# Software-pipelining of the up-projection loop in the convolutional feed-forward: Silu, gT rounding and weight-split halves moved between trips on the Scalar and Vector engines

A Trainium2 kernel in raw Bass, reviewed for correctness before it was run.

## The reference

~~~python
import jax, jax.numpy as jnp
from jax import lax
import numpy as np
D_MODEL = 1024
BATCH = 1
SEQ = 256
DEPTH = 4
CHUNK = 64
N_MIXERS = 3
HEAD_DIM = 64
N_HEADS = D_MODEL // HEAD_DIM
FOX_BLOCK = 128
B_LEFT_CHUNKS = 8
REL_CLIP = 128
C_KV_HEADS = N_HEADS // 8
C_GROUP = N_HEADS // C_KV_HEADS
C_WINDOW = 128
C_LEFT_CHUNKS = C_WINDOW // CHUNK - 1
ROPE_THETA = 10000.0
D_FF = 2816
CONV_WIDTH = 3
PLE_DIM = 256
EPS = 1e-6
FORGET_BIAS = 4.0
N_A = (DEPTH + 2) // 3
N_B = (DEPTH + 1) // 3
N_C = DEPTH // 3
kernel_name = "hybrid_streaming_fox_relpos_swa_convffn"
def rms_norm(x, g):
    xf = x.astype(jnp.float32)
    y = xf * lax.rsqrt(jnp.mean(xf * xf, axis=-1, keepdims=True) + EPS)
    return (y * g.astype(jnp.float32)).astype(x.dtype)
def rope(x):
    S = x.shape[1]
    half = HEAD_DIM // 2
    inv = ROPE_THETA ** (-jnp.arange(half, dtype=jnp.float32) / half)
    ang = jnp.arange(S, dtype=jnp.float32)[:, None] * inv[None, :]
    cos = jnp.cos(ang)[None, :, None, :]
    sin = jnp.sin(ang)[None, :, None, :]
    xf = x.astype(jnp.float32)
    x1, x2 = xf[..., :half], xf[..., half:]
    return jnp.concatenate([x1 * cos - x2 * sin, x2 * cos + x1 * sin], axis=-1).astype(x.dtype)
def chunk_band(x, n_prev):
    B, S, H, Dh = x.shape
    nc = S // CHUNK
    xp = jnp.pad(x, ((0, 0), (n_prev * CHUNK, 0), (0, 0), (0, 0)))
    xc = xp.reshape(B, nc + n_prev, CHUNK, H, Dh)
    band = jnp.stack([xc[:, w:w + nc] for w in range(n_prev + 1)], axis=2)
    return band.reshape(B, nc, (n_prev + 1) * CHUNK, H, Dh)
def band_valid(nc, n_prev):
    c_idx = jnp.arange(nc)[:, None]
    w = jnp.arange((n_prev + 1) * CHUNK)[None, :] // CHUNK
    return c_idx - n_prev + w >= 0
def fox_mixer(h, w_in, b_f, qn, kn):
    B, S, D = h.shape
    proj = h @ w_in
    q = rms_norm(proj[..., :D].reshape(B, S, N_HEADS, HEAD_DIM), qn)
    k = rms_norm(proj[..., D:2 * D].reshape(B, S, N_HEADS, HEAD_DIM), kn)
    v = proj[..., 2 * D:3 * D].reshape(B, S, N_HEADS, HEAD_DIM)
    log_f = jax.nn.log_sigmoid((proj[..., 3 * D:] + b_f).astype(jnp.float32))
    cum = jnp.cumsum(log_f, axis=1).transpose(0, 2, 1)
    scale = HEAD_DIM ** -0.5
    outs = []
    for start in range(0, S, FOX_BLOCK):
        end = start + FOX_BLOCK
        s = jnp.einsum('bqhd,bkhd->bhqk', q[:, start:end], k[:, :end]).astype(jnp.float32) * scale
        s = s + cum[:, :, start:end, None] - cum[:, :, None, :end]
        mask = (start + jnp.arange(FOX_BLOCK))[:, None] >= jnp.arange(end)[None, :]
        s = jnp.where(mask, s, -jnp.inf)
        pr = jax.nn.softmax(s, axis=-1).astype(v.dtype)
        outs.append(jnp.einsum('bhqk,bkhd->bqhd', pr, v[:, :end]))
    return jnp.concatenate(outs, axis=1).reshape(B, S, D)
def chunk_relpos_mixer(h, w_in, rel_bias, qn, kn):
    B, S, D = h.shape
    nc = S // CHUNK
    L = (B_LEFT_CHUNKS + 1) * CHUNK
    proj = h @ w_in
    q = rms_norm(proj[..., :D].reshape(B, S, N_HEADS, HEAD_DIM), qn)
    k = rms_norm(proj[..., D:2 * D].reshape(B, S, N_HEADS, HEAD_DIM), kn)
    v = proj[..., 2 * D:].reshape(B, S, N_HEADS, HEAD_DIM)
    qc = q.reshape(B, nc, CHUNK, N_HEADS, HEAD_DIM)
    kb = chunk_band(k, B_LEFT_CHUNKS)
    vb = chunk_band(v, B_LEFT_CHUNKS)
    s = jnp.einsum('bcqhd,bckhd->bchqk', qc, kb).astype(jnp.float32) * (HEAD_DIM ** -0.5)
    rel = B_LEFT_CHUNKS * CHUNK + jnp.arange(CHUNK)[:, None] - jnp.arange(L)[None, :]
    idx = jnp.clip(rel, -REL_CLIP, REL_CLIP) + REL_CLIP
    bias = rel_bias[idx].astype(jnp.float32).transpose(2, 0, 1)
    s = s + bias[None, None]
    valid = band_valid(nc, B_LEFT_CHUNKS)
    s = jnp.where(valid[None, :, None, None, :], s, -jnp.inf)
    pr = jax.nn.softmax(s, axis=-1).astype(vb.dtype)
    return jnp.einsum('bchqk,bckhd->bcqhd', pr, vb).reshape(B, S, D)
def swa_sink_mixer(h, w_in, sinks, qn, kn):
    B, S, D = h.shape
    nc = S // CHUNK
    kvd = C_KV_HEADS * HEAD_DIM
    proj = h @ w_in
    q = rope(rms_norm(proj[..., :D].reshape(B, S, N_HEADS, HEAD_DIM), qn))
    k = rope(rms_norm(proj[..., D:D + kvd].reshape(B, S, C_KV_HEADS, HEAD_DIM), kn))
    v = proj[..., D + kvd:].reshape(B, S, C_KV_HEADS, HEAD_DIM)
    qc = q.reshape(B, nc, CHUNK, C_KV_HEADS, C_GROUP, HEAD_DIM)
    kb = chunk_band(k, C_LEFT_CHUNKS)
    vb = chunk_band(v, C_LEFT_CHUNKS)
    s = jnp.einsum('bcqngd,bcknd->bcngqk', qc, kb).astype(jnp.float32) * (HEAD_DIM ** -0.5)
    valid = band_valid(nc, C_LEFT_CHUNKS)
    s = jnp.where(valid[None, :, None, None, None, :], s, -jnp.inf)
    sink = jnp.broadcast_to(
        sinks.astype(jnp.float32).reshape(C_KV_HEADS, C_GROUP)[None, None, :, :, None, None],
        s.shape[:-1] + (1,))
    pr = jax.nn.softmax(jnp.concatenate([s, sink], axis=-1), axis=-1)[..., :-1].astype(vb.dtype)
    return jnp.einsum('bcngqk,bcknd->bcqngd', pr, vb).reshape(B, S, D)
def conv_ffn(h, w_up, conv_w, conv_b, w_down):
    u = h @ w_up
    u = lax.conv_general_dilated(
        u, conv_w[:, None, :], window_strides=(1,), padding=[(CONV_WIDTH - 1, 0)],
        dimension_numbers=('NWC', 'WIO', 'NWC'), feature_group_count=2 * D_FF) + conv_b
    gate, up = u[..., :D_FF], u[..., D_FF:]
    return (jax.nn.silu(gate) * up) @ w_down
def setup_inputs(seed: int = 0) -> dict:
    key = jax.random.key(seed)
    ks = jax.random.split(key, 24)
    f32 = jnp.float32
    D = D_MODEL
    nrm = lambda k, shape, s: jax.random.normal(k, shape, f32) * s
    gain = lambda k, shape: 1.0 + 0.05 * jax.random.normal(k, shape, f32)
    c_cols = D + 2 * C_KV_HEADS * HEAD_DIM
    return {
        "x": nrm(ks[0], (BATCH, SEQ, D), 1.0),
        "p": nrm(ks[1], (DEPTH, BATCH, SEQ, PLE_DIM), 1.0),
        "attn_norm": gain(ks[2], (DEPTH, D)),
        "w_in_a": nrm(ks[3], (N_A, D, 3 * D + N_HEADS), D ** -0.5),
        "b_f": FORGET_BIAS + 0.5 * jax.random.normal(ks[4], (N_A, N_HEADS), f32),
        "qn_a": gain(ks[5], (N_A, HEAD_DIM)),
        "kn_a": gain(ks[6], (N_A, HEAD_DIM)),
        "w_in_b": nrm(ks[7], (N_B, D, 3 * D), D ** -0.5),
        "rel_bias": nrm(ks[8], (N_B, 2 * REL_CLIP + 1, N_HEADS), 0.5),
        "qn_b": gain(ks[9], (N_B, HEAD_DIM)),
        "kn_b": gain(ks[10], (N_B, HEAD_DIM)),
        "w_in_c": nrm(ks[11], (N_C, D, c_cols), D ** -0.5),
        "sinks": nrm(ks[12], (N_C, N_HEADS), 0.5),
        "qn_c": gain(ks[13], (N_C, HEAD_DIM)),
        "kn_c": gain(ks[14], (N_C, HEAD_DIM)),
        "w_o": nrm(ks[15], (DEPTH, D, D), D ** -0.5),
        "ffn_norm": gain(ks[16], (DEPTH, D)),
        "w_up": nrm(ks[17], (DEPTH, D, 2 * D_FF), D ** -0.5),
        "conv_w": nrm(ks[18], (DEPTH, CONV_WIDTH, 2 * D_FF), CONV_WIDTH ** -0.5),
        "conv_b": nrm(ks[19], (DEPTH, 2 * D_FF), 0.01),
        "w_down": nrm(ks[20], (DEPTH, D_FF, D), D_FF ** -0.5),
        "ple_norm": gain(ks[21], (DEPTH, D)),
        "w_ple_gate": nrm(ks[22], (DEPTH, D, D), D ** -0.5),
        "w_ple_proj": nrm(ks[23], (DEPTH, PLE_DIM, D), PLE_DIM ** -0.5),
    }
def reference(x, p, attn_norm, w_in_a, b_f, qn_a, kn_a, w_in_b, rel_bias, qn_b, kn_b,
              w_in_c, sinks, qn_c, kn_c, w_o, ffn_norm, w_up, conv_w, conv_b, w_down,
              ple_norm, w_ple_gate, w_ple_proj):
    for i in range(DEPTH):
        m, j = i % N_MIXERS, i // N_MIXERS
        h = rms_norm(x, attn_norm[i])
        if m == 0:
            o = fox_mixer(h, w_in_a[j], b_f[j], qn_a[j], kn_a[j])
        elif m == 1:
            o = chunk_relpos_mixer(h, w_in_b[j], rel_bias[j], qn_b[j], kn_b[j])
        else:
            o = swa_sink_mixer(h, w_in_c[j], sinks[j], qn_c[j], kn_c[j])
        x = x + o @ w_o[i]
        x = x + conv_ffn(rms_norm(x, ffn_norm[i]), w_up[i], conv_w[i], conv_b[i], w_down[i])
        gate = jax.nn.sigmoid(rms_norm(x, ple_norm[i]) @ w_ple_gate[i])
        x = x + gate * (p[i] @ w_ple_proj[i])
    return x
_drawn_inputs = setup_inputs
def setup_inputs(seed=0):
    import zlib
    import numpy as np
    out = dict(_drawn_inputs(seed))
    spreads = {}
    factors = {'qn_a': 3.612,
     'kn_a': 4.14,
     'qn_b': 8.0,
     'kn_b': 8.0,
     'sinks': 8.0,
     'qn_c': 8.0,
     'kn_c': 8.0,
     'conv_b': 4.768,
     'ple_norm': 3.917}
    for name, (base, spread) in spreads.items():
        noise = np.random.default_rng([zlib.crc32(name.encode()), seed]).standard_normal(out[name].shape)
        drawn = base * np.exp(spread * noise) if base else spread * noise
        out[name] = __import__('jax').numpy.asarray(drawn.astype(out[name].dtype))
    for name, factor in factors.items():
        out[name] = (out[name] * factor).astype(out[name].dtype)
    return out
~~~

## The kernel before

This version passed the check below.

Parts that the change does not touch are left out, as marked.

~~~python
from contextlib import ExitStack
import concourse.bass as bass
from concourse import mybir
import numpy as np
F32 = mybir.dt.float32
F32R = mybir.dt.float32r
ALU = mybir.AluOpType
ACT = mybir.ActivationFunctionType
AX = mybir.AxisListType
P = 128
D = 1024
SEQ = 256
DEPTH = 4
TT = SEQ // P
KC = D // P
HEADS = 16
HD = 64
D_FF = 2816
FC = D_FF // P
PLE = 256
EPS = 1e-6
CHUNK = 64
BIG = 1.0e30
FOX, REL, SWA = 0, 1, 2
MIXER = [i % 3 for i in range(DEPTH)]
UNIT = 2048
HALF = UNIT // 2
RING = 4
RAW = 4
IN_UNITS = {FOX: 12, REL: 12, SWA: 5}
ROW_UNITS = 4
DOWN_UNITS = FC // 2
DOWN_TAIL = 3
FIRST_IN, FIRST_O, FIRST_PLE, FIRST_UP, FIRST_DOWN, FIRST_GATE = [], [], [], [], [], []
# ... lines 35 to 43 left out
UNITS = _u
BLOCKS = {
# ... lines 46 to 49 left out
SEQUENCE = {m: [(0, 0), (1, 0), (0, 1), (1, 1)] + [(i, t) for i in range(2, len(b)) for t in range(TT)]
            for m, b in BLOCKS.items()}
FIRST_BLOCK = [sum(len(BLOCKS[m]) for m in MIXER[:i]) for i in range(DEPTH)]
ITEMS = {m: [s for s in SEQUENCE[m] if b[s[0]][0] != "v"] for m, b in BLOCKS.items()}
VS = {m: [s for s in SEQUENCE[m] if "v" in b[s[0]][0]] for m, b in BLOCKS.items()}
FIRST_ITEM = [sum(len(ITEMS[m]) for m in MIXER[:i]) for i in range(DEPTH)]
FIRST_V = [sum(len(VS[m]) for m in MIXER[:i]) for i in range(DEPTH)]
C_MASKF, C_MASKW, C_MASKB, C_SEL, C_COS, C_SIN, C_END = np.cumsum([0, SEQ, SEQ, 64, HEADS, 64, 128]).tolist()
S_GAIN, S_SINK, S_END = np.cumsum([0, DEPTH * 2 * HD, HEADS]).tolist()
CUM_LO = 32
PAIRS = HEADS // 2
LAG = {FOX: 1, REL: 1, SWA: 2}
EARLY_PIECES = {FOX: 8, REL: 8, SWA: 3}
STEP_PIECES = {FOX: {0: (8, 9), 1: (10, 11), 2: (12,), 3: (13,), 4: (14,), 5: (15,)}, SWA: {0: (3,)}}
STEP_PIECES[REL] = STEP_PIECES[FOX]
ITEMS_AFTER_PIECE = {FOX: {1: (2,), 3: (3,), 6: (4,), 7: (5,)}, SWA: {0: (2,), 1: (3,)}}
ITEMS_AFTER_PIECE[REL] = ITEMS_AFTER_PIECE[FOX]
STEP_ITEMS = {FOX: {1: (6, 7)}, REL: {1: (6, 7)}, SWA: {2: (4,), 3: (5,)}}
RSTD_ORDER = {FOX: range(8), REL: range(8), SWA: (0, 2, 1, 3, 4, 5)}
STEP_O = {FOX: {6: ((0, 0),), 7: ((1, 0),), 8: ((0, 1), (1, 1))},
          SWA: {6: ((0, 0),), 8: ((1, 0), (0, 1)), 9: ((1, 1),), 10: ((2, 0),)}}
STEP_O[REL] = STEP_O[FOX]
O_TAIL = {FOX: ((2, 0), (2, 1), (3, 0), (3, 1)), SWA: ((2, 1), (3, 0), (3, 1))}
O_TAIL[REL] = O_TAIL[FOX]
BEFORE_STEP_V = {FOX: {2: (1,)}, REL: {2: (1,)}, SWA: {}}
STEP_V = {FOX: {1: (0,), 4: (2,), 5: (3,)}, SWA: {}}
STEP_V[REL] = STEP_V[FOX]
STEP_SPLITS = {FOX: {1: (16,), 2: (17, 18), 3: (19,), 4: (20,), 5: (21,), 6: (22,), 7: (23,)},
               SWA: {1: (8,), 2: (9,)}}
STEP_SPLITS[REL] = STEP_SPLITS[FOX]
LAST_UNIT = [u for L in range(DEPTH) for u in (FIRST_PLE[L] - 1, FIRST_GATE[L] - 1, FIRST_GATE[L] + ROW_UNITS - 1)]
# ... lines 81 to 86 left out
class Chain:
# ... lines 88 to 92 left out
    def wait(self):
        self.engine.wait_ge(self.sem, self.n)
def over_units(engine, first, count, body, peel=False):
    turns = count // RING
    def call(j, i):
# ... lines 98 to 109 left out
def trunk(nc, weights, x_in, p_in, gains, smalls, gainT_in, bf_in, conv, wf_in, rel_in, ident_in, consts_in, out):
    with ExitStack() as ctx:
        sb = lambda name, shape, dt=F32, c=ctx: c.enter_context(nc.sbuf_tensor(name, shape, dt))
        sem = lambda name: ctx.enter_context(nc.semaphore(name))
# ... lines 114 to 126 left out
        ctx.enter_context(nc.sbuf_tensor("pad", [P, 8], F32))
# ... lines 128 to 175 left out
        SC = {FOX: 4, REL: 4, SWA: 6}
# ... lines 177 to 182 left out
        psum = ctx.enter_context(nc.psum_tensor("bank", [P, 8, 512], F32))
# ... lines 184 to 319 left out
        def _(sp):
            for t in range(TT):
# ... lines 322 to 325 left out
                for g in range(t * 2, t * 2 + 2):
                    sp.dma_start(w_raw[:, g, :], weights[g]).then_inc(raw_landed[g], 16)
            turns = 2 * UNITS // RAW
            with sp.Fori(1, turns) as i:
                for j in range(RAW):
                    sp.wait_ge(lo_ready, i * RAW + (j - RAW + 1))
                    sp.dma_start(w_raw[:, j, :], weights[i * RAW + j]).then_inc(raw_landed[j], 16)
            for g in range(turns * RAW, 2 * UNITS):
                sp.wait_ge(lo_ready, g - RAW + 1)
                sp.dma_start(w_raw[:, g % RAW, :], weights[g]).then_inc(raw_landed[g % RAW], 16)
            for t in range(TT):
                for b in range(2):
# ... lines 338 to 343 left out
        def _(act):
            own = Chain(act, act_own)
            def split_hi(u, slot, half, first=False, halves=(0, 1)):
                for q in halves:
                    raw, loads = half(q)
                    act.wait_ge(raw_landed[raw], loads * 16)
                    if not first and q == halves[0]:
                        act.wait_ge(unit_used, u - (RING - 1))
                    nc.scalar.activation(w_hi[:, slot, q * HALF:(q + 1) * HALF], w_raw[:, raw, :], ACT.Copy).then_inc(hi_ready, 1)
            def split_next(u):
                if u + RING < UNITS:
                    split_hi(u + RING, u % RING, half_of(u + RING))
            def split_half(first, j):
                u = first + j // 2 + RING
                split_hi(u, u % RING, half_of(u), halves=(j % 2,))
            def later(half):
                return lambda q: (half(q)[0], half(q)[1] + 2 * RING // RAW)
            def split_looped(u, slot, half, k):
                split_hi(u + RING, slot, later(half))
            def square(n, t):
                for b in range(2):
# ... lines 365 to 372 left out
            def round_hT(n, t):
                for b in range(2):
                    act.wait_ge(tr_done, 4 * n + 2 * t + b + 1)
                    nc.scalar.activation(hT_hi[:, 4 * b:4 * b + 4, t * P:(t + 1) * P],
                                         row_bank(n, t, b)[:, :].rearrange("p (c s) -> p c s", c=4),
                                         ACT.Copy).then_inc(hT_hi_ready, 1)
            def sigmoids(L, t):
                for b in range(2):
                    wait_tile(act, 3 * L + 2, t, b)
                    nc.scalar.activation(tok[:, t, b * 512:(b + 1) * 512], acc[2 * t + b][:, :],
                                         ACT.Sigmoid).then_inc(sg_ready, 1)
            def norm(n, units, before=None, between=None):
                units = list(units)
                if before:
                    before(0)
                    split_half(units[0], 0)
                    square(n, 0)
                    split_half(units[0], 1)
                    split_next(units[1])
                else:
# ... lines 393 to 408 left out
            square(0, 0)
            split_hi(0, 0, half_of(0), first=True)
            round_hT(0, 0)
            square(0, 1)
            split_hi(1, 1, half_of(1), first=True)
            split_hi(2, 2, half_of(2), first=True)
            round_hT(0, 1)
            split_hi(3, 3, half_of(3), first=True)
            act.wait_ge(small_landed, 80)
            nc.scalar.activation(wf_hi[:], wf_raw[:], ACT.Copy).then_inc(wf_hi_ready, 1)
            nc.scalar.activation(nsink[:], sink, ACT.Copy, scale=-1.0).then_inc(sink_ready, 1)
            act.wait_ge(consts_landed, 16)
            nc.scalar.activation(sel[:], sel_raw, ACT.Copy).then_inc(sel_ready, 1)
            for L in range(DEPTH):
                m = MIXER[L]
                item0, v0 = FIRST_ITEM[L], FIRST_V[L]
                act.wait_ge(p_landed, 16 * (L + 1))
                nc.scalar.activation(p_hi[:], p_raw[:], ACT.Copy).then_inc(ps_hi, 1)
                def copy_items(*items):
                    for i in items:
# ... lines 429 to 432 left out
                        nc.scalar.activation(hi[:, c:c + k, t * P:(t + 1) * P],
                                             item_bank(m, i)[:, 0:k * P].rearrange("p (c s) -> p c s", c=k),
                                             ACT.Copy, scale=1.0 if m == SWA else item_gain(L, i)).then_inc(qkT_hi_ready, 1)
                def evacuate_item(i):
                    blk, t = ITEMS[m][i]
# ... lines 438 to 440 left out
                    if n >= 3:
                        act.wait_ge(qk_tr, n - 2)
                    nc.scalar.activation(qn[:, n % 3, 0:cols], src[:, 0:cols], ACT.Copy).then_inc(raw_ready, 1)
                    if n:
                        act.wait_ge(hsum_ready, n)
                    nc.scalar.activation(sq[:, 0:cols], src[:, 0:cols], ACT.Square, scale=HD ** -0.5).then_inc(sq_ready, 1)
                    if BLOCKS[m][blk][0] == "kv":
                        for twice in range(2):
                            ins = nc.scalar.activation(
                                v_hi[:, t, 0:256].rearrange("p (h c d) -> p h c d", c=2, d=HD)[:, :, twice, :],
                                src[:, P:2 * P].rearrange("p (h d) -> p h d", d=HD), ACT.Copy)
                        ins.then_inc(v_hi_ready, 1)
                def evacuate_v(j):
                    blk, t = VS[m][j]
                    c = BLOCKS[m][blk][1]
                    wait_block(act, L, blk, t)
                    nc.scalar.activation(v_hi[:, t, c * 512:(c + 1) * 512], in_bank(blk, t)[:, :], ACT.Copy).then_inc(v_hi_ready, 1)
                def gate_logs():
                    act.wait_ge(f_z, L // 3 + 1)
# ... lines 460 to 464 left out
                def round_cum():
                    act.wait_ge(cum_sum, L // 3 + 1)
                    act.wait_ge(cum_zero, 1)
                    nc.scalar.activation(cum[HD:HD + HEADS, :], fz[:], ACT.Copy)
                    nc.scalar.activation(cum[0:HEADS, :], fz[:], ACT.Copy).then_inc(cum_hi_ready, 1)
                if L == 0:
                    act.wait_ge(gainT_ready, 3)
# ... lines 472 to 521 left out
                def round_pT(h):
# ... lines 523 to 525 left out
                    if PAIRS * L + pair >= 2:
                        act.wait_ge(pv_done, PAIRS * L + pair - 1)
                    nc.scalar.activation(pT_hi[:, pair % 2, h % 2, :], pt_bank(h)[:, 0:3 * P], ACT.Copy).then_inc(pt_hi_ready, 1)
                def round_o(pair):
                    act.wait_ge(pv_done, PAIRS * L + pair + 1)
# ... lines 531 to 534 left out
                    for e in range(2):
                        r = slice(e * HD, (e + 1) * HD)
                        ins = nc.scalar.activation(hT_hi[r, pair, :], value_bank(pair)[r, e * SEQ:(e + 1) * SEQ], ACT.Copy)
                    ins.then_inc(o_hi_ready, 1)
                for s in range(PAIRS + LAG[m] + 2):
                    for j in BEFORE_STEP_V[m].get(s, ()):
                        evacuate_v(j)
                    if m == SWA:
                        if LAG[m] <= s < PAIRS + LAG[m]:
                            round_pT(2 * (s - LAG[m]))
                            round_pT(2 * (s - LAG[m]) + 1)
                        if s >= LAG[m] + 2:
                            round_o(s - LAG[m] - 2)
                        if s < PAIRS:
                            sink_exps(s)
                    if s < PAIRS:
                        exps(2 * s)
                        exps(2 * s + 1)
                    if m != SWA and s >= LAG[m] + 2:
                        round_o(s - LAG[m] - 2)
                    if m == SWA and s == 0:
                        evacuate_item(5)
                    for j in STEP_V[m].get(s, ()):
                        evacuate_v(j)
                    if m != SWA and LAG[m] <= s < PAIRS + LAG[m]:
                        round_pT(2 * (s - LAG[m]))
                        round_pT(2 * (s - LAG[m]) + 1)
                    copy_items(*STEP_ITEMS[m].get(s, ()))
                    for j in STEP_SPLITS[m].get(s, ()):
                        split_half(first, j)
                    if s == PAIRS + 1:
                        split_next(FIRST_O[L])
                n1 = 3 * L + 1
                split_next(FIRST_O[L] + 1)
                split_next(FIRST_O[L] + 2)
                square(n1, 0)
                square(n1, 1)
                act.wait_ge(ple_first, L + 1)
                for b in range(2):
                    nc.scalar.activation(pp[:, 0, b * 512:(b + 1) * 512], ple_banks[b][:, :], ACT.Copy).then_inc(pp_first, 1)
                round_hT(n1, 0)
                split_half(FIRST_O[L] + 3, 0)
                round_hT(n1, 1)
                split_half(FIRST_O[L] + 3, 1)
                split_next(FIRST_PLE[L])
                def up_unit(u, slot, half, k):
                    b = slot % 2
                    act.wait_ge(unit_used, u + 1)
                    if not isinstance(k, int) or FC * L + k >= 1:
                        act.wait_ge(up_sum, k + FC * L)
                    nc.scalar.activation(cross_c[:], up_banks(L, slot)[:, :, SEQ:2 * SEQ], ACT.Copy).then_inc(cross_out, 1)
                    split_hi(u + RING, slot, later(half), halves=(0,))
                    act.wait_ge(up_sum, k + (FC * L + 1))
                    c = conv_sb[:, L, k, :]
                    if not isinstance(k, int) or FC * L + k >= 2:
                        act.wait_ge(gT_ready, k + (FC * L - 1))
                    nc.scalar.activation(gate_c[:, b, :], both_c[:, 0, :], ACT.Identity,
                                         bias=c[:, 3:4], scale=c[:, 2:3]).then_inc(conv_first, 1)
                    nc.scalar.activation(up_c[:, b, :], both_c[:, 1, :], ACT.Identity,
                                         bias=c[:, 7:8], scale=c[:, 6:7]).then_inc(conv_first, 1)
                    split_hi(u + RING, slot, later(half), halves=(1,))
                    act.wait_ge(conv_done, k + (FC * L + 1))
                    nc.scalar.activation(gate_c[:, b, :], gate_c[:, b, :], ACT.Silu).then_inc(silu_done, 1)
                    act.wait_ge(prod_done, k + (FC * L + 1))
                    nc.scalar.activation(gT_hi[:, k, :], gate_c[:, b, :], ACT.Copy).then_inc(gT_hi_ready, 1)
                act.preload_act_table(ACT.Silu)
                over_units(act, FIRST_UP[L], FC, up_unit, peel=L == 0)
                over_units(act, FIRST_DOWN[L], DOWN_UNITS - DOWN_TAIL, split_looped)
                norm(3 * L + 2, group(L, "down"))
                act.preload_act_table(ACT.Sigmoid)
                if L + 1 < DEPTH:
                    norm(3 * L + 3, group(L, "gate"), before=lambda t: sigmoids(L, t))
                else:
                    sigmoids(L, 0)
                    sigmoids(L, 1)
        @block.vector
        def _(dve):
            own = Chain(dve, dve_own)
            def split_lo(u, slot, half, halves=(0, 1)):
                for q in halves:
                    dve.wait_ge(hi_ready, u * 2 + (q + 1))
                    cols = slice(q * HALF, (q + 1) * HALF)
                    nc.vector.tensor_tensor(w_lo[:, slot, cols], w_raw[:, half(q)[0], :], w_hi[:, slot, cols].bitcast(F32),
                                            ALU.subtract).then_inc(lo_ready, 1)
            def split_next(u):
                if u + RING < UNITS:
                    split_lo(u + RING, u % RING, half_of(u + RING))
            def split_half(first, j):
                u = first + j // 2 + RING
                split_lo(u, u % RING, half_of(u), halves=(j % 2,))
            def split_looped(u, slot, half, k):
                split_lo(u + RING, slot, half)
            def add_tile(n, t):
                for b in range(2):
                    c = slice(b * 512, (b + 1) * 512)
                    wait_tile(dve, n - 1, t, b)
                    nc.vector.tensor_tensor(x[:, t, c], x[:, t, c], row_bank(n, t, b)[:, :], ALU.add).then_inc(x_ready, 1)
            def add_gated(L, t):
                for b in range(2):
                    c = slice(b * 512, (b + 1) * 512)
                    dve.wait_ge(sg_ready, 4 * L + 2 * t + b + 1)
                    if t == 0 and b == 0:
                        dve.wait_ge(pp_first, 2 * (L + 1))
                        dve.wait_ge(pp_second, 2 * (L + 1))
                    own.inc(nc.vector.tensor_tensor(tok[:, t, c], tok[:, t, c], pp[:, t, c], ALU.mult))
                    own.wait()
                    nc.vector.tensor_tensor(x[:, t, c], x[:, t, c], tok[:, t, c], ALU.add).then_inc(x_ready, 1)
            def normalise(n, t):
                dve.wait_ge(rstd_ready, 2 * n + t + 1)
                if n == 0:
                    dve.wait_ge(gain0_landed, 16)
                else:
# ... lines 647 to 651 left out
            def rest_hT(n, t):
                for b in range(2):
                    dve.wait_ge(hT_hi_ready, 4 * n + 2 * t + b + 1)
                    part = (slice(None), slice(4 * b, 4 * b + 4), slice(t * P, (t + 1) * P))
                    nc.vector.tensor_tensor(hT_lo[part], row_bank(n, t, b)[:, :].rearrange("p (c s) -> p c s", c=4),
                                            hT_hi[part].bitcast(F32), ALU.subtract).then_inc(hT_ready, 1)
            def norm(n, units, add, between=None):
                units = list(units)
                add(0)
                if n % 3 == 0:
                    split_half(units[0], 0)
                    normalise(n, 0)
                    split_half(units[0], 1)
                    split_half(units[1], 0)
                    rest_hT(n, 0)
                    split_half(units[1], 1)
                    add(1)
                    split_next(units[-2])
# ... lines 670 to 686 left out
            normalise(0, 0)
            split_lo(0, 0, half_of(0))
            rest_hT(0, 0)
            dve.wait_ge(x_landed[1], 16)
            normalise(0, 1)
            split_lo(1, 1, half_of(1))
            split_lo(2, 2, half_of(2))
            rest_hT(0, 1)
            split_lo(3, 3, half_of(3))
            dve.wait_ge(wf_hi_ready, 1)
            nc.vector.tensor_tensor(wf_lo[:], wf_raw[:], wf_hi[:].bitcast(F32), ALU.subtract).then_inc(wf_ready, 1)
            for L in range(DEPTH):
# ... lines 699 to 712 left out
                def turn_item(i):
# ... lines 714 to 724 left out
                    if i >= 2:
                        dve.wait_ge(qn_ready, n - 1)
                    halves = lambda a: a.rearrange("p (h a d) -> p h a d", a=2, d=HD // 2)
                    src, dst, table = halves(qn[:, n % 3, 0:cols]), halves(rope_s[:, i % 2, 0:cols]), rtab[:, which, 1, t, :]
                    for a in range(2):
                        ins = nc.vector.tensor_tensor(dst[:, :, a, :], src[:, :, 1 - a, :],
# ... lines 731 to 733 left out
                def rest_items(*items):
                    for i in items:
# ... lines 736 to 738 left out
                        t = ITEMS[m][i][1]
                        part = (slice(None), slice(c, c + k), slice(t * P, (t + 1) * P))
                        src = item_bank(m, i)[:, 0:k * P].rearrange("p (c s) -> p c s", c=k)
                        if m == SWA:
# ... lines 743 to 747 left out
                def rest_v(j):
# ... lines 749 to 755 left out
                    else:
                        for twice in range(2):
                            at = lambda a: a[:, t, 0:256].rearrange("p (h c d) -> p h c d", c=2, d=HD)[:, :, twice, :]
                            ins = nc.vector.tensor_tensor(at(v_lo), src[:, P:2 * P].rearrange("p (h d) -> p h d", d=HD),
                                                          at(v_hi).bitcast(F32), ALU.subtract)
                    ins.then_inc(v_ready, 1)
                def gate_in():
                    k = L // 3
                    dve.wait_ge(f_done, k + 1)
                    nc.vector.tensor_scalar(fz[:], aux[1][0:HEADS, 0:SEQ], bf[:, k:k + 1], None, ALU.add).then_inc(f_z, 1)
                def gate_sum():
                    k = L // 3
                    own.inc(nc.vector.tensor_scalar(fmin[:], fz[:], 0.0, None, ALU.min))
                    own.wait()
                    dve.wait_ge(f_ln, k + 1)
# ... lines 771 to 871 left out
                for s in range(PAIRS + LAG[m] + 2):
# ... lines 873 to 884 left out
                            rest_o(s - LAG[m] - 2)
                    else:
                        for j in STEP_SPLITS[m].get(s - 1, ()):
                            split_half(first, j)
                    if s < PAIRS:
                        invert_sums(2 * s)
                        invert_sums(2 * s + 1)
                    if m == SWA:
                        for j in STEP_SPLITS[m].get(s - 1, ()):
                            split_half(first, j)
                    else:
                        if s >= LAG[m] + 2:
                            rest_o(s - LAG[m] - 2)
                        for j in STEP_V[m].get(s, ()):
                            rest_v(j)
                        if LAG[m] <= s < PAIRS + LAG[m]:
                            rest_pT(2 * (s - LAG[m]))
                            rest_pT(2 * (s - LAG[m]) + 1)
                    rest_items(*STEP_ITEMS[m].get(s, ()))
                    if m == SWA and s < 2:
                        sum_item(4 + s)
                        turn_item(4 + s)
                    if s == PAIRS + 1:
                        split_next(FIRST_O[L])
                n1 = 3 * L + 1
                split_next(FIRST_O[L] + 1)
                split_half(FIRST_O[L] + 2, 0)
                add_tile(n1, 0)
                split_half(FIRST_O[L] + 2, 1)
                add_tile(n1, 1)
                normalise(n1, 0)
                normalise(n1, 1)
                rest_hT(n1, 0)
                split_half(FIRST_O[L] + 3, 0)
                rest_hT(n1, 1)
                split_half(FIRST_O[L] + 3, 1)
                dve.wait_ge(unit_used, FIRST_PLE[L] + 1)
                for b in range(2):
                    nc.vector.tensor_copy(pp[:, 1, b * 512:(b + 1) * 512], ple_banks[2 + b][:, :]).then_inc(pp_second, 1)
                split_next(FIRST_PLE[L])
                def up_unit(u, slot, half, k):
                    b = slot % 2
                    c = conv_sb[:, L, k, :]
                    dve.wait_ge(cross_out, k + (FC * L + 1))
                    nc.vector.tensor_tensor(both_c[:], up_banks(L, slot)[:, :, 0:SEQ], cross_c[:], ALU.add).then_inc(up_sum, 1)
                    split_lo(u + RING, slot, half, halves=(0,))
                    dve.wait_ge(conv_first, k * 2 + (2 * FC * L + 2))
                    for tap in (1, 0):
                        lag = 2 - tap
                        for side, buf in ((0, gate_c), (1, up_c)):
                            if tap == 0:
                                dve.wait_ge(conv_tap, k * 2 + (2 * FC * L + side + 1))
                            ins = nc.vector.scalar_tensor_tensor(
                                buf[:, b, lag:SEQ], both_c[:, side, 0:SEQ - lag],
                                c[:, 4 * side + tap:4 * side + tap + 1], buf[:, b, lag:SEQ], ALU.mult, ALU.add)
                            if tap == 1:
                                ins.then_inc(conv_tap, 1)
                    ins.then_inc(conv_done, 1)
                    split_lo(u + RING, slot, half, halves=(1,))
                over_units(dve, FIRST_UP[L], FC, up_unit)
                over_units(dve, FIRST_DOWN[L], DOWN_UNITS - DOWN_TAIL, split_looped)
                norm(3 * L + 2, group(L, "down"), lambda t: add_tile(3 * L + 2, t))
                if L + 1 < DEPTH:
                    norm(3 * L + 3, group(L, "gate"), lambda t: add_gated(L, t))
                else:
                    add_gated(L, 0)
                    add_gated(L, 1)
        @block.gpsimd
        def _(pool):
            own = Chain(pool, pool_own)
            def load_gain(n):
                pool.wait_ge(tok_ready, 4 * n)
                pool.dma_start(gain[:], bass.AP(gains.tensor, n * D, [[0, P], [1, D]])).then_inc(gain_landed, 16)
            def load_bias(pair):
                pool.dma_start(rel[:, pair % 2, :, :], rel_in[:, 2 * pair:2 * pair + 2, :]).then_inc(rel_landed[pair % 2], 16)
            def rsqrt(dst, src, width, done):
                own.inc(nc.gpsimd.tensor_scalar(src, src, EPS, None, ALU.add))
                own.wait()
                nc.gpsimd.tensor_tensor(dst, src, neghalf[:, 0:width], ALU.pow).then_inc(done, 1)
            def norm_rstd(n):
                for t in range(TT):
                    pool.wait_ge(ssq_ready, 2 * n + t + 1)
                    own.inc(nc.gpsimd.tensor_tensor(ssq[:, t, 0:1], ssq[:, t, 0:1], ssq[:, t, 1:2], ALU.add))
                    own.wait()
                    rsqrt(rstd[:, t:t + 1], ssq[:, t, 0:1], 1, rstd_ready)
            own.inc(nc.gpsimd.memset(neghalf[:], -0.5))
            own.wait()
            pool.dma_start(small[:], bass.AP(smalls.tensor, 0, [[0, P], [1, S_END]])).then_inc(small_landed, 16)
            pool.dma_start(gainT[:], gainT_in).then_inc(small_landed, 16)
            norm_rstd(0)
            pool.dma_start(p_raw[:], p_in[0]).then_inc(p_landed, 16)
            pool.dma_start(wf_raw[:], wf_in).then_inc(small_landed, 16)
            pool.dma_start(bf[:], bf_in).then_inc(small_landed, 16)
            pool.dma_start(consts[:], consts_in).then_inc(consts_landed, 16)
            pool.dma_start(conv_sb[:], conv).then_inc(small_landed, 16)
            nc.gpsimd.memset(cum[:].bitcast(F32), 0.0).then_inc(cum_zero, 1)
            pool.wait_ge(small_landed, 80)
            for L in range(DEPTH):
                if MIXER[L] != SWA:
                    nc.gpsimd.tensor_scalar(gainT[:, L, 0:1], gainT[:, L, 0:1], HD ** -0.5 if MIXER[L] == REL else -(HD ** -0.5),
                                            None, ALU.mult).then_inc(gainT_ready, 1)
            own.inc(nc.gpsimd.tensor_scalar(hgain[:, :, 0, :], hgain[:, :, 0, :], HD ** -0.5, None, ALU.mult))
            own.wait()
            for L in range(DEPTH):
                m = MIXER[L]
# ... lines 990 to 1023 left out
                def turn_item(i):
# ... lines 1025 to 1036 left out
                    copies = item_place(m, i)[3] * P // cols
                    part = lambda a: a.rearrange("p (h d) -> p h d", d=HD).unsqueeze(2).to_broadcast([P, heads, copies, HD])
                    nc.gpsimd.tensor_tensor(qn[:, n % 3, 0:copies * cols].rearrange("p (h c d) -> p h c d", c=copies, d=HD),
                                            part(rope_c[:, 0:cols]), part(rope_s[:, i % 2, 0:cols]), ALU.add).then_inc(qn_ready, 1)
# ... lines 1041 to 1082 left out
                load_gain(3 * L + 2)
                def up_unit(u, slot, half, k):
                    b = slot % 2
                    pool.wait_ge(silu_done, k + (FC * L + 1))
                    nc.gpsimd.tensor_tensor(gate_c[:, b, :], gate_c[:, b, :], up_c[:, b, :], ALU.mult).then_inc(prod_done, 1)
                    pool.wait_ge(gT_hi_ready, k + (FC * L + 1))
                    nc.gpsimd.tensor_tensor(gT_lo[:, k, :], gate_c[:, b, :], gT_hi[:, k, :].bitcast(F32), ALU.subtract).then_inc(gT_ready, 1)
                over_units(pool, FIRST_UP[L], FC, up_unit)
                norm_rstd(3 * L + 2)
                if L + 1 < DEPTH:
                    load_gain(3 * L + 3)
        @block.tensor
        def _(pe):
            def three(out_ap, l_hi, l_lo, r_hi, r_lo, start, stop):
                nc.tensor.matmul(out_ap, l_hi, r_hi, start=start, stop=False, skip_group_check=True)
                nc.tensor.matmul(out_ap, l_hi, r_lo, start=False, stop=False, skip_group_check=True)
                return nc.tensor.matmul(out_ap, l_lo, r_hi, start=False, stop=stop, skip_group_check=True)
            def transpose_tok(n, t):
                for b in range(2):
# ... lines 1102 to 1106 left out
                    last.then_inc(tr_done, 1)
            def rows_unit(first, k, count, t, left_hi, left_lo, banks, chunks=(0, 1)):
                slot = (first + k) % RING
                ts = slice(t * P, (t + 1) * P)
                for j in chunks:
                    c = 2 * k + j
                    for l, ws in ((left_hi, (w_hi, w_lo)), (left_lo, (w_hi,))):
                        for w in ws:
                            for b in range(2):
                                col = j * D + b * 512
                                last = nc.tensor.matmul(
                                    banks[2 * t + b][:, :], l[:, c, ts], w[:, slot, col:col + 512],
                                    start=(c == 0 and l is left_hi and w is w_hi),
                                    stop=(c == 2 * count - 1 and l is left_lo), skip_group_check=True)
                return last
            def last_rows_unit(first, k, count, t, left_hi, left_lo, banks):
                slot = (first + k) % RING
                ts = slice(t * P, (t + 1) * P)
                for b in range(2):
                    for j in range(2):
                        c = 2 * k + j
                        for l, w in ((left_hi, w_hi), (left_hi, w_lo), (left_lo, w_hi)):
                            col = j * D + b * 512
                            last = nc.tensor.matmul(banks[2 * t + b][:, :], l[:, c, ts], w[:, slot, col:col + 512], start=False,
                                                    stop=(j == 1 and l is left_lo), skip_group_check=True)
                    if b == 0:
                        last.then_inc(half_done, 1)
                return last
            def wait_unit(u):
                pe.wait_ge(lo_ready, u * 2 + 2)
            def second_pass(first, ks, count, left_hi, left_lo, next_norm):
                for k in ks:
                    if k == ks[-1] and next_norm is not None:
                        transpose_tok(next_norm, 0)
                    rows = last_rows_unit if k == ks[-1] else rows_unit
                    rows(first, k, count, 1, left_hi, left_lo, acc).then_inc(unit_used, 1)
            pe.wait_ge(ident_landed, 16)
            transpose_tok(0, 0)
            for L in range(DEPTH):
# ... lines 1146 to 1148 left out
                def in_unit(i, g, u, t):
# ... lines 1150 to 1153 left out
                    for c in range(chunks):
                        k = chunks * g + c
                        col = slice(c * width, (c + 1) * width)
                        last = three(in_bank(i, t)[:, 0:width], hT_hi[:, k, ts], hT_lo[:, k, ts],
                                     w_hi[:, u % RING, col], w_lo[:, u % RING, col], k == 0, k == KC - 1)
                    return last
                def transpose_items(*items):
# ... lines 1161 to 1265 left out
                def values(pair):
                    pe.wait_ge(pt_ready, HEADS * L + 2 * pair + 2)
                    if pair in (0, 4):
                        pe.wait_ge(v_ready, FIRST_V[L] + (2 if m == SWA or pair == 0 else 4))
                    if pair < 2 and m != SWA:
                        pe.wait_ge(qkT_ready, item0 + len(ITEMS[m]) - 1 + pair)
# ... lines 1272 to 1323 left out
                pe.wait_ge(pp_first, 2 * (L + 1))
                def up_unit(u, slot, half, k):
                    wait_unit(u)
                    if not isinstance(k, int) or FC * L + k >= 2:
                        pe.wait_ge(up_sum, k + (FC * L - 1))
                    for side in range(2):
                        for c in range(KC):
# ... lines 1331 to 1343 left out
                for k in range(head):
                    wait_unit(FIRST_DOWN[L] + k)
                    pe.wait_ge(gT_ready, FC * L + 2 * k + 2)
                    for t in range(TT):
                        last = rows_unit(FIRST_DOWN[L], k, DOWN_UNITS, t, gT_hi, gT_lo, acc)
                    last.then_inc(unit_used, 1)
                for k in tail:
                    wait_unit(FIRST_DOWN[L] + k)
                    pe.wait_ge(gT_ready, FC * L + 2 * k + 2)
                    rows = last_rows_unit if k == tail[-1] else rows_unit
                    last = rows(FIRST_DOWN[L], k, DOWN_UNITS, 0, gT_hi, gT_lo, acc)
# ... lines 1355 to 1365 left out
                second_pass(FIRST_GATE[L], list(range(ROW_UNITS)), ROW_UNITS, hT_hi, hT_lo, n0 + 3 if L + 1 < DEPTH else None)
def in_units(w, order=None):
    w = w.reshape(KC, P, w.shape[1])
    out = []
# ... lines 1370 to 1398 left out
def kernel(**inputs):
# ... lines 1400 to 1413 left out
    arrays = {
# ... lines 1415 to 1419 left out
        "gainT_in": np.tile(np.stack(heads).transpose(2, 0, 1), (2, 1, 1)),
# ... lines 1421 to 1429 left out
    args = {k: nc.dram_tensor(k, val.shape, F32, kind="ExternalInput").ap() for k, val in arrays.items()}
    out = nc.dram_tensor("out", (SEQ, D), F32, kind="ExternalOutput").ap()
# ... lines 1432 to 1435 left out
~~~

## The change

The up-projection loop had the Scalar engine wait inside each trip for the Vector taps and the GpSimd product of that same trip. The change delays Silu and the `gT_hi` rounding by one trip, so the Scalar engine finishes unit k-1 while unit k's bank sum and taps run. The two weight-split halves are moved to fill the remaining waits, and the Vector engine does half 1 of the previous unit's refill after the next bank sum. The first turn is peeled so that trip 0 skips the delayed work, and short epilogues after each loop finish the last unit.

~~~diff
--- before.py
+++ after.py
@@ -576,30 +576,38 @@
                 split_half(FIRST_O[L] + 3, 0)
                 round_hT(n1, 1)
                 split_half(FIRST_O[L] + 3, 1)
                 split_next(FIRST_PLE[L])
+                def silu(b, count):
+                    act.wait_ge(conv_done, count)
+                    nc.scalar.activation(gate_c[:, b, :], gate_c[:, b, :], ACT.Silu).then_inc(silu_done, 1)
+                def round_g(b, count, k):
+                    act.wait_ge(prod_done, count)
+                    nc.scalar.activation(gT_hi[:, k, :], gate_c[:, b, :], ACT.Copy).then_inc(gT_hi_ready, 1)
                 def up_unit(u, slot, half, k):
                     b = slot % 2
                     act.wait_ge(unit_used, u + 1)
                     if not isinstance(k, int) or FC * L + k >= 1:
                         act.wait_ge(up_sum, k + FC * L)
                     nc.scalar.activation(cross_c[:], up_banks(L, slot)[:, :, SEQ:2 * SEQ], ACT.Copy).then_inc(cross_out, 1)
-                    split_hi(u + RING, slot, later(half), halves=(0,))
+                    if not isinstance(k, int) or k:
+                        silu(1 - b, k + FC * L)
                     act.wait_ge(up_sum, k + (FC * L + 1))
                     c = conv_sb[:, L, k, :]
                     if not isinstance(k, int) or FC * L + k >= 2:
                         act.wait_ge(gT_ready, k + (FC * L - 1))
                     nc.scalar.activation(gate_c[:, b, :], both_c[:, 0, :], ACT.Identity,
                                          bias=c[:, 3:4], scale=c[:, 2:3]).then_inc(conv_first, 1)
                     nc.scalar.activation(up_c[:, b, :], both_c[:, 1, :], ACT.Identity,
                                          bias=c[:, 7:8], scale=c[:, 6:7]).then_inc(conv_first, 1)
+                    split_hi(u + RING, slot, later(half), halves=(0,))
+                    if not isinstance(k, int) or k:
+                        round_g(1 - b, k + FC * L, k + -1)
                     split_hi(u + RING, slot, later(half), halves=(1,))
-                    act.wait_ge(conv_done, k + (FC * L + 1))
-                    nc.scalar.activation(gate_c[:, b, :], gate_c[:, b, :], ACT.Silu).then_inc(silu_done, 1)
-                    act.wait_ge(prod_done, k + (FC * L + 1))
-                    nc.scalar.activation(gT_hi[:, k, :], gate_c[:, b, :], ACT.Copy).then_inc(gT_hi_ready, 1)
                 act.preload_act_table(ACT.Silu)
-                over_units(act, FIRST_UP[L], FC, up_unit, peel=L == 0)
+                over_units(act, FIRST_UP[L], FC, up_unit, peel=True)
+                silu((FIRST_UP[L] + FC - 1) % RING % 2, FC * (L + 1))
+                round_g((FIRST_UP[L] + FC - 1) % RING % 2, FC * (L + 1), FC - 1)
                 over_units(act, FIRST_DOWN[L], DOWN_UNITS - DOWN_TAIL, split_looped)
                 norm(3 * L + 2, group(L, "down"))
                 act.preload_act_table(ACT.Sigmoid)
                 if L + 1 < DEPTH:
@@ -926,9 +934,10 @@
                     b = slot % 2
                     c = conv_sb[:, L, k, :]
                     dve.wait_ge(cross_out, k + (FC * L + 1))
                     nc.vector.tensor_tensor(both_c[:], up_banks(L, slot)[:, :, 0:SEQ], cross_c[:], ALU.add).then_inc(up_sum, 1)
-                    split_lo(u + RING, slot, half, halves=(0,))
+                    if not isinstance(k, int) or k:
+                        split_lo(u + (RING - 1), (slot - 1) % RING, lambda q: ((half(q)[0] - 2) % RAW, None), halves=(1,))
                     dve.wait_ge(conv_first, k * 2 + (2 * FC * L + 2))
                     for tap in (1, 0):
                         lag = 2 - tap
                         for side, buf in ((0, gate_c), (1, up_c)):
@@ -939,10 +948,11 @@
                                 c[:, 4 * side + tap:4 * side + tap + 1], buf[:, b, lag:SEQ], ALU.mult, ALU.add)
                             if tap == 1:
                                 ins.then_inc(conv_tap, 1)
                     ins.then_inc(conv_done, 1)
-                    split_lo(u + RING, slot, half, halves=(1,))
-                over_units(dve, FIRST_UP[L], FC, up_unit)
+                    split_lo(u + RING, slot, half, halves=(0,))
+                over_units(dve, FIRST_UP[L], FC, up_unit, peel=True)
+                split_half(FIRST_UP[L], 2 * FC - 1)
                 over_units(dve, FIRST_DOWN[L], DOWN_UNITS - DOWN_TAIL, split_looped)
                 norm(3 * L + 2, group(L, "down"), lambda t: add_tile(3 * L + 2, t))
                 if L + 1 < DEPTH:
                     norm(3 * L + 3, group(L, "gate"), lambda t: add_gated(L, t))
~~~

## The check

The check is the build for the chip, then a run in the instruction-level simulator with its race detector on. The run must end, and the outputs must be finite and agree with the reference within bounds. The ways it can end:

A. it passes
B. a data race: two accesses to the same memory (SBUF, PSUM or DRAM) that nothing orders, a PSUM bank conflict among them
C. a semaphore race: a wait that different increments can meet, or an increment or clear that is not ordered with a wait and can change what the wait sees
D. deadlock or hang: instructions wait on each other for ever, whether the build finds the cycle, the simulator stops, or the run times out
E. NaN or inf turns up in an output or on the way
F. wrong values: finite, but they differ from the reference by more than the check allows
G. a read of memory that was never written or still holds another tile's data, or an access out of bounds
H. the build refuses the kernel: no space, an operand or instruction that the hardware rules do not allow, or a check of the builder such as low-precision accumulation
I. the chip stops the program with an error

## The review, before the run

Notation: k is the unit within the layer, u = FIRST_UP + k, b = u % 2. Counts are relative to FC*L.

**`gate_c` / `up_c`, two buffers.** This is the riskiest part, because Silu and the rounding now run a trip late.
- Units alternate in parity, so `1 - b` in trip k is unit k-1's buffer.
- `silu(1 - b, k + FC * L)` waits for `conv_done` = k, which is unit k-1's last tap. The GpSimd product follows `silu_done`. `round_g` waits for `prod_done` = k and writes `gT_hi[k-1]`.
- The buffer is next written in trip k+1, which waits for `gT_ready` = k. That count means GpSimd has finished unit k-1, its `gT_lo` read included. The `gT_hi_ready` it needs was issued in trip k, so two buffers still suffice and no cycle forms.
- At a layer boundary, L=2 starts with b=0, as L=1 ended (u=118 after u=92). The `gT_ready` wait alone is one short there, but the down matmuls waited for all `gT_ready`, and ACT waits for `unit_used`. This is unchanged.

**`both_c` / `cross_c`.** DVE overwrites `both_c` in trip k+1. By then it has passed `conv_first` = 2k+2, so both ACT reads are done. ACT rewrites `cross_c` only after `up_sum` = k. The Trainium skill's VectorE page says a same-engine read-after-write needs a semaphore. DVE's sum-to-tap path still runs through `up_sum` and `conv_first`, and tap 1 to tap 0 through `conv_tap`.

**Order of `lo_ready` and `hi_ready`.**
- ACT still emits half 0 then half 1 of u+4.
- DVE emits half 1 of u+3, then half 0 of u+4, so the sequence stays monotonic.
- Trip 0 skips half 1. Unit FIRST_UP+3 = FIRST_PLE+4 was already split whole by `split_next(FIRST_PLE[L])`.
- The epilogue `split_half(FIRST_UP[L], 2 * FC - 1)` resolves to unit FIRST_UP+21+4, half 1, which is exactly the missing one.

**Slots.** For unit u+3 the ring slot is `(slot - 1) % RING`. The raw slot is (2(u-1)+q) % 4, which equals `(half(q)[0] - 2) % RAW`. `split_lo` never uses the load count, so `None` is harmless. The `hi_ready` wait is 2(u+3)+2, which is correct. Overwriting `w_lo` is safe because the ACT split behind that count waited for `unit_used` = u, so unit u-1 was consumed.

**Raw-ring deadlock.**
- ACT's half 1 in trip k is raw load 2u+9. SP issues it once `lo_ready` reaches 2u+6, which covers half 1 of unit u+2. DVE now does that half in trip k-1, after its sum.
- Half 0 needs half 0 of u+2, from the end of DVE trip k-2.
- DVE's new wait in trip k needs only the end of ACT trip k-1.
- PE needs unit u complete, which is reached in DVE trip k-3.
- ACT's Silu in trip k needs DVE trip k-1's taps, which come before any wait on ACT trip k. No cycle exists.

**Totals per layer.** Silu and rounding run for k = 1..21 (units 0..20) plus the epilogue, which gives 22 each. The epilogue waits use FC*(L+1), and its parity comes from u = FIRST_UP+21. GpSimd's loop still expects 22.

**Peeling and symbolic indices.** With 22 units there are five turns of four and two remainder units. `peel=True` makes k=0 a Python int. The remainder units k=20 and 21 are truthy, so they keep the delayed work. In the loop k is at least 4, so `gT_hi[:, k + -1, :]` starts at 3 or above. A negative addend on a symbolic k was already used in `k + (FC * L - 1)` at L=0. The body of `over_units` is not shown, but ACT already used peel at L=0.

**PSUM.** DVE still reads the banks after `cross_out`, and PE still waits for `up_sum` before reuse. The moved Silu touches SBUF only.

**Numerics.** The same operations run on the same operands in the same arithmetic order, and no new memory is read.

The least trusted place is DVE's delayed half-1 split, with its shifted slot, raw index and count. All three work out.

Chances: A 92%, B 2%, C 1%, D 2%, E 0.3%, F 1%, G 0.5%, H 1%, I 0.2%.

Forecast: A.

## The result

The version failed with a data race.

~~~text
RaceCondition: Single-core race (core 0)
WRITE(both_c) without proper synchronization with prior op READ(both_c) which is DVE instruction #207, but this WRITE is only synchronized with DVE instructions through #206.
Prior Instruction I-3593 : DVE TensorScalarPtr wait:S[conv_tap]>=1 out=[dt.float32@gate_c_set+258:[[512, 128], [1, 254]]] in=[dt.float32@both_c_set:[[512, 128], [1, 254]], dt.float32@conv_sb_set:[[704, 128], [1, 1]], dt.float32@gate_c_set+258:[[512, 128], [1, 254]]] op0=AluOpType.mult reverse0=False op1=AluOpType.add reverse1=False apply_transpose=False is_tensor_scalar_addr=False is_scalar_tensor_tensor=True is_tensor_tensor_scan=False negate_second_output=False 
Current Instruction I-3599 : DVE TensorTensor wait:S[cross_out]>=2 out=[dt.float32@both_c_set:[[512, 128], [1, 512]]] in=[dt.float32@bank_set+3072:[[4096, 128], [512, 2], [1, 256]], dt.float32@cross_c_set:[[512, 128], [1, 512]]] op=AluOpType.add  update:S[up_sum]++1
~~~

## The repair

A later version passed the same check. Against the failing version:

~~~diff
--- before.py
+++ after.py
@@ -928,18 +928,20 @@
                 split_half(FIRST_O[L] + 3, 1)
                 dve.wait_ge(unit_used, FIRST_PLE[L] + 1)
                 for b in range(2):
                     nc.vector.tensor_copy(pp[:, 1, b * 512:(b + 1) * 512], ple_banks[2 + b][:, :]).then_inc(pp_second, 1)
                 split_next(FIRST_PLE[L])
                 def up_unit(u, slot, half, k):
                     b = slot % 2
                     c = conv_sb[:, L, k, :]
                     dve.wait_ge(cross_out, k + (FC * L + 1))
+                    if not isinstance(k, int) or FC * L + k >= 1:
+                        dve.wait_ge(conv_done, k + FC * L)
                     nc.vector.tensor_tensor(both_c[:], up_banks(L, slot)[:, :, 0:SEQ], cross_c[:], ALU.add).then_inc(up_sum, 1)
                     if not isinstance(k, int) or k:
                         split_lo(u + (RING - 1), (slot - 1) % RING, lambda q: ((half(q)[0] - 2) % RAW, None), halves=(1,))
                     dve.wait_ge(conv_first, k * 2 + (2 * FC * L + 2))
                     for tap in (1, 0):
                         lag = 2 - tap
                         for side, buf in ((0, gate_c), (1, up_c)):
                             if tap == 0:
                                 dve.wait_ge(conv_tap, k * 2 + (2 * FC * L + side + 1))
~~~

## Why

The tool names `both_c`, one sum tile rewritten in every trip of the up-projection loop. Trip k's DVE sum writes it, ACT's two Identity activations read it, and DVE's four taps read it. The next trip's sum must come after all of these reads. After the change no semaphore wait orders it behind the tap 0 reads.

**Locating the two instructions**
- The prior op waits `S[conv_tap]>=1`. The code gives `k * 2 + (2 * FC * L + side + 1)`, so L = 0, k = 0, side = 0. Its output `gate_c_set+258` is 256 + 2, meaning buffer 1 and lag 2, which is tap 0. It is the gate side's tap 0 of trip 0.
- The current op waits `S[cross_out]>=2`. The code gives `k + (FC * L + 1)`, so it is the sum of trip 1. It writes all 512 columns of `both_c`.
- The taps run in the order tap 1 gate, tap 1 up, tap 0 gate, tap 0 up. Tap 0 gate is DVE #207, so #206 is tap 1 up. The wait for `conv_tap` on tap 0 up establishes that #206 finished. No DVE wait before the trip 1 sum covers #207 or the tap after it.

**Where the ordering used to come from**
- Before the change, ACT ended trip k with `act.wait_ge(conv_done, k + (FC * L + 1))`, then Silu and rounding. Only in trip k+1 did it issue the `cross_c` copy that increments `cross_out`.
- DVE's wait for `cross_out` = k+2 therefore implied `conv_done` = k+1, so all four taps of trip k were complete. The write-after-read order on `both_c` ran through ACT, with no line stating it.

**What the change did**
- ACT's trip k+1 now issues the copy first and calls `silu(1 - b, k + FC * L)` afterwards. By that copy, ACT's latest wait on `conv_done` is for k, from the Silu issued in trip k. For k = 0 it has waited for no taps in this loop.
- `cross_out` can thus reach 2 while the tap 0 instructions of trip 0 are unordered with the next sum.
- Other routes fall short:
  - `conv_first` orders ACT's reads, not DVE's.
  - The `hi_ready` wait of the half 0 split in trip k follows ACT's split of that trip, and by then ACT's latest wait on `conv_done` is still for k, which does not cover trip k's taps.
  - The `lo_ready` increment after the taps reaches ACT through SP only at a later weight load.

**The repair**
- It adds `dve.wait_ge(conv_done, k + FC * L)` before the sum. `conv_done` is incremented by the last tap 0 instruction, so the wait places the write after trip k-1's taps.
- It cannot block for ever, because DVE issues that increment in the preceding trip, earlier in its own program order.
- It restores a real ordering edge, so it cures the fault rather than hiding it.
- The guard `if not isinstance(k, int) or FC * L + k >= 1:` only skips the wait at the first unit of layer 0, where no earlier tap exists. At k = 0 of later layers the wait adds no order, since ACT's epilogue Silu of the layer before already waited for that same count, `FC * L`.
- No other line changes. The delayed Silu, rounding and split halves stay, and that version passed.

The tool stopped at the first pair it met. The same missing edge holds in trips 1 to 21 of every layer by the code, though the failing run printed only one.

## On a chip

The evidence does not settle whether silicon would corrupt data. The Trainium skill's VectorE page measures stale same-engine reads after writes, not a write overtaking earlier reads, and it says one intervening DVE op removed the read hazard; here the other tap 0 and a `split_lo` stand between the reported read and the write, and a `split_lo` stands after the last tap. Harm therefore looks unlikely, but no page guarantees the order and only the checker has objected.

## The review in hindsight

The miss is in the `both_c` paragraph: "DVE overwrites `both_c` in trip k+1. By then it has passed `conv_first` = 2k+2, so both ACT reads are done." That lists ACT's two reads and stops, although the `scalar_tensor_tensor` lines read `both_c[:, side, 0:SEQ - lag]` four times. The next sentences check the sum-to-tap read-after-write and the tap-to-tap order, but never the tap-to-next-sum write-after-read. In effect that order was left to DVE program order, though the paragraph itself cites the need for a semaphore for a read-after-write on one engine.

The removed line `act.wait_ge(conv_done, k + (FC * L + 1))` showed it before any run. It stood ahead of the next trip's `cross_out` increment, and its replacement inside `silu` stands after that increment. Asking what `cross_out` = k+2 now implies gives `conv_done` = k, one trip short.

The review gave B 2% and put its least trust in the delayed split. The repaired version kept that split unchanged and passed. The `gate_c` analysis likewise covered code the repair left alone.

## What to carry to other kernels

When a wait is moved later past an increment, list everything that waiters on that increment were getting from it for free. For each buffer with a single copy, check the next write against every reader, including readers on the writer's own engine. Software pipelining by one trip can cost one count in such an indirect edge; if that count was the one needed, add a direct wait for each reader left unordered, as the repair does with `conv_done`.
